# A change to a kernel

A Trainium2 kernel in raw Bass. Each change is traced through the code before it is run; then its result is given, and at the end why.

## The inputs

From the reference program:

~~~python
D_MODEL = 1024
BATCH = 1
SEQ = 512
DEPTH = 2
HEAD_DIM = 64
CHUNK = 64
MIX_HALF = D_MODEL // 2
N_EVEN = (DEPTH + 1) // 2
N_ODD = DEPTH // 2
NORM_EPS = 1e-6
RWKV_HEADS = MIX_HALF // HEAD_DIM
RWKV_DECAY_RANK = 64
RWKV_ICLR_RANK = 64
RWKV_GATE_RANK = 128
RWKV_IN = 3 * MIX_HALF + RWKV_DECAY_RANK + RWKV_ICLR_RANK + RWKV_GATE_RANK
RWKV_GN_EPS = 64e-5
RWKV_DECAY_SCALE = float(np.exp(-0.5))
GLA_HEADS = 4
GLA_DV = MIX_HALF // GLA_HEADS
GLA_DK = GLA_DV // 2
GLA_KEY = GLA_HEADS * GLA_DK
GLA_GATE_RANK = 16
GLA_GATE_NORM = 16.0
GLA_IN = 2 * GLA_KEY + MIX_HALF + GLA_GATE_RANK + MIX_HALF
HGRN_HEADS = 4
HGRN_DV = MIX_HALF // HGRN_HEADS
HGRN_DK = HGRN_DV // 2
HGRN_KEY = HGRN_HEADS * HGRN_DK
HGRN_IN = 2 * HGRN_KEY + 2 * MIX_HALF
SSD_HEADS = MIX_HALF // HEAD_DIM
SSD_GROUPS = 2
SSD_STATE = 64
SSD_CONV = 4
SSD_XBC = MIX_HALF + 2 * SSD_GROUPS * SSD_STATE
SSD_IN = MIX_HALF + SSD_XBC + SSD_HEADS
EVEN_IN = RWKV_IN + GLA_IN
ODD_IN = HGRN_IN + SSD_IN
~~~

The reference program's inputs, by name, type and shape:

~~~text
x: float32 [1, 512, 1024]
c: float32 [1, 1024]
norm_gain: float32 [2, 2, 1024]
w_ada: float32 [2, 1024, 6144]
b_ada: float32 [2, 6144]
w_in_even: float32 [1, 1024, 3344]
w_in_odd: float32 [1, 1024, 2824]
w_out: float32 [2, 1024, 1024]
a_mu: float32 [1, 1792]
a_w0: float32 [1, 512]
a_w_up: float32 [1, 64, 512]
a_a0: float32 [1, 512]
a_a_up: float32 [1, 64, 512]
a_g_up: float32 [1, 128, 512]
a_k_k: float32 [1, 512]
a_k_a: float32 [1, 512]
a_r_k: float32 [1, 8, 64]
a_ln_gain: float32 [1, 512]
a_ln_bias: float32 [1, 512]
b_alpha_up: float32 [1, 16, 256]
b_alpha_bias: float32 [1, 256]
b_norm_gain: float32 [1, 128]
c_lb: float32 [2, 256]
c_norm_gain: float32 [1, 128]
d_conv_w: float32 [1, 4, 768]
d_conv_b: float32 [1, 768]
d_dt_bias: float32 [1, 8]
d_a_log: float32 [1, 8]
d_skip: float32 [1, 8]
d_norm_gain: float32 [1, 512]
w_router: float32 [1024, 16]
router_bias: float32 [16]
w_gate: float32 [2, 16, 1024, 512]
w_up: float32 [2, 16, 1024, 512]
w_down: float32 [2, 16, 512, 1024]
final_gain: float32 [1024]
~~~

## The kernel

This version passes the check below. Parts that the changes do not touch are left out, as marked.

~~~python
from contextlib import ExitStack
import concourse.bass as bass
from concourse import mybir
F32 = mybir.dt.float32
I32 = mybir.dt.int32
ALU = mybir.AluOpType
ACT = mybir.ActivationFunctionType
AX_X = mybir.AxisListType.X
P = 128
D = 1024
T = 512
KD = D // P
# ... lines 13 to 31 left out
def lane_plan():
    runs = []
# ... lines 34 to 39 left out
    first = [run for run in runs if run[0] == 0]
# ... lines 41 to 51 left out
def load_plan(places):
    at = {phase: i for i, phase in enumerate(phase_order())}
# ... lines 54 to 67 left out
def columns():
    at = {}
# ... lines 70 to 107 left out
def trunk(nc, A, out):
# ... lines 109 to 111 left out
    PLAN = chunk_plan()
    with ExitStack() as ctx:
# ... lines 114 to 116 left out
        def sem(name):
            if name not in made:
                made[name] = ctx.enter_context(nc.semaphore(name))
            return made[name]
        PS = ctx.enter_context(nc.psum_tensor("banks", [P, 8, 512], F32))
        ring = sb("ring", RING * SLOT)
        xT_ = sb("x_features", KD * T)
        xT = xT_[:, :].rearrange("p (k t) -> p k t", t=T)
        h_ = sb("h_features", KD * T)
        h = h_[:, :].rearrange("p (k t) -> p k t", t=T)
        y_ = sb("y_features", KD * T)
        y = y_[:, :].rearrange("p (k t) -> p k t", t=T)
        work = sb("work", 20992)
        KEEP = 7168
# ... lines 131 to 135 left out
        LV = [1, 2, 4, 8, 16, 32, 64]
        lev_up = {hh: cst(P) for hh in LV}
# ... lines 138 to 140 left out
        pair64 = {hh: cst(2, 64) for hh in LV[:6]}
        mask_tmp = work[:, 19968:19968 + P]
        gain_row = cst(2, T)
# ... lines 144 to 151 left out
        alup = small(256)
# ... lines 153 to 195 left out
        def slot_w(kind, l, i):
            if kind == "in":
# ... lines 198 to 207 left out
        def first_src(i):
            return A["w_ada"][0].rearrange("(k p) n -> p k n", p=P)[:, 2 * i:2 * i + 2, 0:2048]
# ... lines 210 to 212 left out
        def w_src(key):
            kind, l, i = key
            if kind == "first":
                return first_src(i)
            if kind == "ada":
                return A["w_ada"][l].rearrange("(k p) n -> p k n", p=P)[:, :, i * 512:(i + 1) * 512]
            if kind == "out":
                return A["w_out"][l].rearrange("(k p) n -> p k n", p=P)[:, :, i * 512:(i + 1) * 512]
            w = (A["w_in_even"], A["w_in_odd"])[l][0].rearrange("(k p) n -> p k n", p=P)
# ... lines 222 to 256 left out
        both = both_padded[:, 0:NT, :]
# ... lines 258 to 282 left out
        before, _ = zone(work, while_sorting, mo_at[0])
# ... lines 284 to 291 left out
        ohf = before(2 * NT, HALF_ROWS)
        la, la_at = zone(work, KEEP, 20992)
        lq = la(2, T)
        lk = la(2, T)
# ... lines 296 to 307 stand in the diff
        kk_ = kz(4, T)
        vv = kz(4, T)
        wad = kz(T)
        gdp = kz(T)
# ... lines 312 to 339 left out
        zs = sz(4, T)
        xsF = sz(4, T)
        Bf = sz(T)
        Cp = sz(2, T)
# ... lines 344 to 352 left out
        Stm = alup.rearrange("p (a b) -> p a b", b=64)
        cva2 = [acc[:, 0, :], wup]
        cve2 = [acc[:, 1, :], gup]
        dt_rows = le[:, 0:T]
# ... lines 357 to 359 left out
        (Es_even, ec_even), (Es_odd, ec_odd) = pair(lA.rearrange("p a b -> p (a b)")), pair(lv.rearrange("p a b -> p (a b)"))
# ... lines 361 to 385 left out
        BLOCKS = [
            [(0, 256, 128, "q", 0), (0, 384, 128, "q", 1), (0, 0, 128, "shift", 12), (0, 128, 128, "shift", 13)]
            + [(1, 0, 128, "k", 0), (1, 128, 128, "k", 1), (1, 256, 16, "lora", 0)]
# ... lines 389 to 398 left out
        LOGS, SUMS, LEVELS = 0, 1, 2
        TILE_DECAYS = LEVELS + len(LV) + 1
        KEYS_TURNED = TILE_DECAYS + 1
        OUTPUTS = KEYS_TURNED + 1
        GATED = OUTPUTS + NT
# ... lines 404 to 411 left out
        CONV = [j for _, _, _, kind, j in BLOCKS[1] if kind == "conv"]
        def steps_after(l, n):
            return [step for step, block in enumerate(AFTER[l]) if block == n]
        AB = 2
# ... lines 416 to 423 left out
        lev_n = len(LV)
        def halves(ap, hh):
            v = ap.rearrange("p (n two h) -> p n two h", two=2, h=hh)
            return v[:, :, 0, :], v[:, :, 1, :]
# ... lines 428 to 455 left out
        UNITS = [("first", 0)] + [unit for n in range(27) for i in range(2) for unit in units_at(n, i)]
# ... lines 457 to 489 left out
        def _(sp):
            def load_half(i):
                if i in (GATE_HALVES, GATE_HALVES + 1):
                    sp.wait_ge(sem("proj_done"), NB[0])
                else:
                    sp.wait_ge(sem("unit_summed"), unit_done("half", i - 2) if i >= 2 else unit_done("first", 0))
                l, c = half_layer(i)
                sp.dma_start(half_place(i), A["w_ada"][l].rearrange("(k p) n -> p k n", p=P)
                             [:, :, c:c + 256]).then_inc(sem(f"half_loaded{i % 2}"), 16)
            def load_early(i):
# ... lines 500 to 503 left out
                sp.dma_start(early, A["w_ada"][0].rearrange("(k p) n -> p k n", p=P)
                             [:, :, i * 512:(i + 1) * 512]).then_inc(sem("early_loaded"), 16)
            def load(n):
# ... lines 507 to 510 left out
                if earlier:
                    kind, l, i = earlier[-1]
                    if kind == "first":
                        sp.wait_ge(sem("unit_summed"), i + 1)
                    elif kind == "ada":
                        sp.wait_ge(sem("unit_summed"), unit_done("piece", i))
                    elif kind == "in":
# ... lines 518 to 520 left out
                kind, l, i = PLAN[n]
                dst, src = first_place(i) if kind == "first" else ring_ap(PLAN[n]), w_src(PLAN[n])
                if kind == "in" and len(IN_PIECES[l][i]) == 2:
                    (_, w), (c2, w2) = IN_PIECES[l][i]
                    sp.dma_start(dst[:, :, w:w + w2], A["w_in_even"][0].rearrange("(k p) n -> p k n", p=P)
# ... lines 526 to 528 left out
            ws = [A["w_gate"], A["w_up"], A["w_down"]]
            halves_loaded = 0
            sp.dma_start(work[:, 0:4096].rearrange("p (a d) -> p a d", d=D),
                         A["x"][0].rearrange("(a p) d -> p a d", p=P)).then_inc(sem("x_loaded"), 16)
# ... lines 533 to 544 left out
            for l in range(DEPTH):
# ... lines 546 to 554 left out
                if l == DEPTH - 1:
                    sp.dma_start(gain_row.rearrange("p a b -> p (a b)"),
                                 A["final_gain"].unsqueeze(0).to_broadcast([P, D])).then_inc(sem("gain_loaded"), 16)
# ... lines 558 to 595 left out
        def _(pool):
            steps = [0]
            def link(ins):
                steps[0] += 1
                ins.then_inc(sem("pool_order"), 1)
                pool.wait_ge(sem("pool_order"), steps[0])
            def fill(ap, value):
                link(pool.memset(ap, value))
            def keep_where(ap, base, pattern, mult, cmp=ALU.is_ge, fill_value=0.0):
                link(pool.affine_select(out=ap, in_=ap, compare_op=cmp, fill=fill_value, base=base,
                                        pattern=pattern, channel_multiplier=mult))
            fill(ident, 0.0)
            keep_where(ident, 0, [[-1, P]], 1, ALU.not_equal, 1.0)
            fill(epsc[:, 0:1], EPS)
# ... lines 610 to 615 stand in the diff
            fill(headones, 1.0)
            hv = headones.rearrange("p (n h) -> p n h", h=64)
            keep_where(hv, 0, [[-64, 2], [0, 64]], 1)
            keep_where(hv, 63, [[64, 2], [0, 64]], -1)
            def diagonal(dst, src):
                for c in range(2):
                    cs = slice(64 * c, 64 * c + 64)
# ... lines 623 to 629 left out
            for hh in LV:
                for m, half, lo in ((lev_up[hh], 1, 0), (mask_tmp, 0, hh)):
                    if half == 0 and hh == 64:
                        continue
                    fill(m, 0.0)
                    v = m.rearrange("p (n two h) -> p n two h", two=2, h=hh)[:, :, half, :]
                    nb = P // (2 * hh)
                    fill(v, 1.0)
                    keep_where(v, -lo, [[-2 * hh, nb], [0, hh]], 1)
                    keep_where(v, lo + hh - 1, [[2 * hh, nb], [0, hh]], -1)
                    if hh < 64:
                        diagonal(pair64[hh][:, 1 - half, :], m)
            for m, c in ((reset64, 64), (reset128, 128)):
                fill(m, 1.0)
                fill(m.rearrange("p (n c) -> p n c", c=c)[:, :, 0:1], 0.0)
# ... lines 645 to 649 left out
            for place, run in enumerate(PLACES):
                for i, number in enumerate(place_numbers(*run)):
                    fill(place_of[:, i, place:place + 1], float(number))
            link(pool.iota(scratch_i[:, 0:E], pattern=[[-1, E]], base=0, channel_multiplier=0))
            link(pool.tensor_copy(first_two, scratch_i[:, 0:E]))
            fill(first_two[:, 0:1], 20000.0)
            fill(first_two[:, 1:2], 10000.0)
            pool.memset(idx_tok[:, :], 0).then_inc(sem("pool_const"), 1)
            for l in range(DEPTH):
# ... lines 659 to 678 left out
                for t in range(NT):
                    for k in range(2):
                        pool.indirect_dma_start(
                            cg[:, t * 2 + k, :], None, y_dram,
                            bass.IndirectOffsetOnAxis(ap=idx_dest[:, k * NT + t:k * NT + t + 1], axis=0))\
# ... lines 684 to 690 stand in the diff
            steps = [0]
            def link(ins):
                steps[0] += 1
                ins.then_inc(sem("act_order"), 1)
                act.wait_ge(sem("act_order"), steps[0])
# ... lines 696 to 700 left out
            act.dma_start(work[0:KD, 4096 + 2 * P:4096 + 3 * P], A["c"][0].rearrange("(k p) -> k p", p=P)).then_inc(sem("c_loaded"), 16)
            def rows_of(name):
                a = A[name]
# ... lines 704 to 712 left out
            act.wait_ge(sem("pool_const"), 1)
            act.wait_ge(sem("x_turned"), 1)
            sigmoid(cexp, PS[:, 5, 0:KD]).then_inc(sem("setup_exp"), 1)
# ... lines 716 to 722 stand in the diff
                act.activation(xT[:, k, :], PS[:, k % 4, :], ACT.Copy).then_inc(sem("x_copied"), 1)
            def late_parameters():
                act.dma_start(dtb, A["d_dt_bias"].to_broadcast([P, 8])).then_inc(sem("params_loaded"), 16)
                act.dma_start(alog, A["d_a_log"].to_broadcast([P, 8])).then_inc(sem("params_loaded"), 16)
                act.dma_start(rbias, A["router_bias"].unsqueeze(0).to_broadcast([P, E])).then_inc(sem("params_loaded"), 16)
                act.dma_start(rs_skip, A["d_skip"].to_broadcast([P, 8])).then_inc(sem("params_loaded"), 16)
# ... lines 729 to 750 left out
            def combine(l):
# ... lines 752 to 755 left out
                def squares(t):
                    act.wait_ge(sem("comb_added"), NT * l + t + 1)
                    if l < DEPTH - 1:
                        ts = slice(t * P, (t + 1) * P)
# ... lines 760 to 767 left out
                def scale_of(t):
                    ts = slice(t * P, (t + 1) * P)
# ... lines 770 to 788 left out
            def projections(l):
                for n, (c, c0, w, kind, j) in enumerate(BLOCKS[l]):
                    ps = PS[:, n % 2, :]
                    if kind in WITH_ACT:
                        act.wait_ge(sem("proj_done"), l * NB[0] + n + 1)
                        if kind == "shift":
                            ins = act.activation(shifted[j], ps, ACT.Copy, scale=omu[:, j:j + 1])
                        else:
                            ins = sigmoid({"gate": lgate, "f": lg, "z": zs if l else None}[kind][:, j, :], ps)
                        ins.then_inc(sem("proj_act"), 1)
                    if kind == "conv":
# ... lines 800 to 822 left out
            def attention(l, step):
                level = step - LEVELS
                if step == LOGS and l == 0:
                    act.wait_ge(sem("log_pre"), 1)
                    link(act.activation(le, le, ACT.Exp))
                    act.activation(le, le, ACT.Ln, bias=epsc[:, 3:4]).then_inc(sem("log_done"), 1)
# ... lines 829 to 831 left out
                elif step == SUMS or 0 <= level < lev_n - 1:
                    n = 0 if step == SUMS else level + 1
                    act.wait_ge(sem("lev_diff"), lev_n * l + n + 1)
                    act.activation(le, le, ACT.Exp).then_inc(sem("lev_exp"), 1)
                elif step == TILE_DECAYS:
                    act.wait_ge(sem("lev_ready"), (lev_n + 1) * (l + 1))
                    act.activation(le, lgf, ACT.Exp).then_inc(sem("tile_decay"), 1)
                    act.wait_ge(sem("end_keys"), 2 * l + 1)
                    act.activation(le, le, ACT.Exp).then_inc(sem("tile_decay"), 1)
                elif step >= GATED:
                    hd = step - GATED
                    act.wait_ge(sem("o_ready"), l + 1)
                    act.activation(lsq[:, hd, :], PS[:, AB + hd, :], ACT.Square).then_inc(sem("o_sq"), 1)
                    act.wait_ge(sem("o_ms"), 6 * l + hd + 1)
                    link(act.activation(lrms[:, hd, :], PS[:, 6 + l * (hd % 2), :], ACT.Ln, bias=epsc[:, 0:1], scale=1.0 / P))
                    act.activation(lrms[:, hd, :], lrms[:, hd, :], ACT.Exp, scale=-0.5).then_inc(sem("o_rstd"), 1)
            def f2(ap):
                return ap.rearrange("p a b -> p (a b)")
            def front(t, piece):
# ... lines 851 to 871 left out
                elif piece == 2:
                    act.wait_ge(sem("kk_ss"), t + 1)
                    link(act.activation(f2(b1), PS[:, 7, :], ACT.Ln, bias=epsc[:, 2:3]))
# ... lines 875 to 892 left out
            def rwkv():
# ... lines 894 to 900 left out
                for t in range(NT):
# ... lines 902 to 910 left out
                    act.activation(f2(SG[t % 2]), PS[:, 4, :], ACT.Copy).then_inc(sem("ys_copied"), 1)
# ... lines 912 to 917 left out
            def ssd_exp(t):
                b = 2 + 2 * (t % 2)
                act.wait_ge(sem("score_ready"), 3 * NT + t + 1)
                for hd in range(8):
                    ins = act.activation(Es2[t % 2][:, hd, :], PS[:, b + hd // 4, (hd % 4) * P:(hd % 4 + 1) * P], ACT.Relu,
                                         scale=-1.0, bias=cumc[:, t, hd:hd + 1])
# ... lines 924 to 1010 left out
        def _(pe):
            mm = nc.tensor.matmul
            tr = nc.tensor.transpose
            pe.wait_ge(sem("pool_const"), 1)
# ... lines 1015 to 1036 left out
            def first_sums(i):
                if i == 3:
                    pe.wait_ge(sem("half_loaded0"), 16)
                else:
                    arrived(pe, ("first", 0, i))
# ... lines 1042 to 1081 left out
            def projections(l):
                last = -1
                turning = []
                for n, (c, c0, w, kind, j) in enumerate(BLOCKS[l]):
# ... lines 1086 to 1088 left out
                    if kind == "lora":
                        pe.wait_ge(sem("second_piece_loaded"), 16)
                    if n >= 2:
                        pe.wait_ge(sem("proj_copied"), l * NB[0] + n - 1)
                    W = ring_ap(("in", l, c))
                    b = n % 2
                    if kind == "v":
# ... lines 1096 to 1105 stand in the diff
                            if n == 0:
                                pe.wait_ge(sem("h_ready"), KD * 2 * l + k + 1)
                            ins = mm(PS[0:w, b, :], lhsT=W[:, k, c0:c0 + w], rhs=h[:, k, :],
                                     start=(k == 0), stop=(k == KD - 1))
# ... lines 1110 to 1124 left out
                    if l == 0 and units_at(n, 1):
                        for unit in turning + units_at(n, 1):
                            (ada_turn if unit in turning else ada_sums)(unit)
                        turning = units_at(n, 1)
# ... lines 1129 to 1138 stand in the diff
                    at = (lev_n + 1) * l + step - LEVELS
# ... lines 1140 to 1149 stand in the diff
                    for t in range(2):
                        for j in range(2):
                            ins = tr(PS[:, 6, (2 * t + j) * P:(2 * t + j + 1) * P], lkp[:, j, t * P:(t + 1) * P], ident)
                    ins.then_inc(sem("kd_turned"), 1)
                elif OUTPUTS <= step < GATED:
                    t = step - OUTPUTS
                    if t == 0:
                        pe.wait_ge(sem("lev_merged"), (lev_n + 1) * (l + 1))
                    else:
                        pe.wait_ge(sem("ls_ready"), 6 * l + t)
                    for hd in range(4):
                        o = PS[:, AB + hd, t * P:(t + 1) * P]
# ... lines 1162 to 1168 stand in the diff
                        return
                    if t == 0:
                        pe.wait_ge(sem("kdT_ready"), l + 1)
                    for hd in range(4):
                        p0 = 64 * (hd % 2)
                        ins = mm(PS[p0:p0 + 64, 6, (hd // 2) * P:(hd // 2 + 1) * P], lhsT=kdT[:, t, hd * 64:hd * 64 + 64],
                                 rhs=lv[:, t, hd * P:(hd + 1) * P], start=True, stop=True)
                    if t == 0:
                        for j in range(2):
                            ins = tr(PS[:, 6, (2 + j) * P:(3 + j) * P], lkp[:, j, 2 * P:3 * P], ident)
                    ins.then_inc(sem("ls_ps"), 1)
                elif step >= GATED:
                    hd = step - GATED
                    pe.wait_ge(sem("o_sq"), 8 * l + hd + 1)
                    if hd > l:
                        pe.wait_ge(sem("o_rstd"), 6 * l + hd - l)
                    mm(PS[:, 6 + l * (hd % 2), :], lhsT=ones, rhs=lsq[:, hd, :], start=True, stop=True).then_inc(sem("o_ms"), 1)
            def f2(ap):
                return ap.rearrange("p a b -> p (a b)")
            def front(t, piece):
                ts = slice(t * P, (t + 1) * P)
                if piece == 0:
                    if t >= 2:
                        pe.wait_ge(sem("rwkv_done"), t - 1)
                    for j in range(4):
                        js = slice(j * P, (j + 1) * P)
# ... lines 1195 to 1197 left out
                elif piece == 1:
                    pe.wait_ge(sem("front_act"), 3 * t + 1)
                    for j in range(4):
                        js = slice(j * P, (j + 1) * P)
                        ins = mm(PS[:, 6, js], lhsT=gup[:, js], rhs=gdp[:, ts], start=True, stop=True)
                    ins.then_inc(sem("lora_done"), 1)
                elif piece == 2:
                    pe.wait_ge(sem("kk_sq"), t + 1)
                    mm(PS[:, 7, :], lhsT=headones, rhs=f2(B1[t % 2]), start=True, stop=True).then_inc(sem("kk_ss"), 1)
                elif piece == 5:
                    pe.wait_ge(sem("feat_ready"), t + 1)
                    mm(PS[:, 3, :], lhsT=headones, rhs=f2(B1[t % 2]), start=True, stop=True)\
# ... lines 1210 to 1217 left out
            def score(t, n):
# ... lines 1219 to 1226 left out
                for w, (lhs, rhs) in enumerate(pairs):
                    for j in range(4):
                        for c in range(2):
                            for q in range(2):
                                qs, cs = slice(64 * q, 64 * q + 64), slice(64 * c, 64 * c + 64)
# ... lines 1232 to 1277 left out
            def solve(t):
                def hs(q, j):
                    return slice((2 * j + q) * 64, (2 * j + q) * 64 + 64)
                def every():
                    return [(j, q, c) for j in range(4) for q in range(2) for c in range(2)]
                for j, q, c in every():
                    cs = slice(64 * c, 64 * c + 64)
                    mm(PS[cs, 2, (4 * q + j) * 64:(4 * q + j + 1) * 64], lhsT=unit(LP, q, j, c), rhs=Vt[cs, hs(q, j)],
                       start=True, stop=True)
                for j, q, c in every():
                    cs, qs = slice(64 * c, 64 * c + 64), slice(64 * q, 64 * q + 64)
# ... lines 1289 to 1293 left out
                for j, q, c in every():
                    cs, col = slice(64 * c, 64 * c + 64), (4 * q + j) * 64
# ... lines 1296 to 1301 left out
                for c in range(2):
                    cs = slice(64 * c, 64 * c + 64)
                    pe.wait_ge(sem("st_done"), 2 * t + c + 1)
                    for j in range(4):
                        for q in range(2):
                            qs = slice(64 * q, 64 * q + 64)
# ... lines 1308 to 1310 left out
                    for j in range(4):
                        for q in range(2):
                            qs, hq = slice(64 * q, 64 * q + 64), hs(q, j)
                            mm(PS[qs, 4, j * P + 64 * c:j * P + 64 * c + 64], lhsT=ST[qs, j, :], rhs=rho[qs, j, cs],
                               start=True, stop=True)
                    for j in range(4):
                        for q in range(2):
                            qs, hq = slice(64 * q, 64 * q + 64), hs(q, j)
# ... lines 1319 to 1321 left out
                    for j in range(4):
                        for q in range(2):
                            qs, hq = slice(64 * q, 64 * q + 64), hs(q, j)
# ... lines 1325 to 1327 left out
                    for j in range(4):
                        for q in range(2):
                            qs, hq = slice(64 * q, 64 * q + 64), hs(q, j)
# ... lines 1331 to 1335 left out
            def head_sums(t, n):
                pe.wait_ge(sem("gn_in"), 2 * t + n + 1)
                mm(PS[:, 7, :], lhsT=headones, rhs=f2((CS, EB)[n][t % 2]), start=True, stop=True)\
                    .then_inc(sem("gn_sum"), 1)
            def rwkv():
                pe.wait_ge(sem("pool_const"), 2)
# ... lines 1342 to 1419 left out
            def outproj_half(l):
                pe.wait_ge(sem("yhalf"), 2)
                for n in range(KD):
# ... lines 1423 to 1429 left out
                    W = ring_ap(("out", l, n // 4))
# ... lines 1431 to 1436 left out
            def outproj(l):
                pe.wait_ge(sem("mix_done"), l + 1)
                inner = KD - 4 * l
                for n in range(KD):
# ... lines 1441 to 1444 left out
                    W = ring_ap(("out", l, n // 4))
# ... lines 1446 to 1449 left out
            def experts(l):
# ... lines 1451 to 1501 left out
                def weights(part, r):
# ... lines 1503 to 1505 left out
                    for lane, places in enumerate(in_lanes):
                        for i, place in enumerate(places[0:HALF_ROWS // width]):
# ... lines 1508 to 1511 left out
                            parts.append((slice(p0, p0 + width), home_w(home, part)))
# ... lines 1513 to 1559 left out
                with pe.Fori(0, passes) as it:
                    def again(part):
# ... lines 1562 to 1564 left out
                        return [(slice(HALF_ROWS * lane, HALF_ROWS * lane + HALF_ROWS), home_w(home, part))
# ... lines 1566 to 1621 left out
        def _(dve):
            steps = {}
            def link(ins):
                signal(ins, "dve_order")
# ... lines 1626 to 1629 left out
            def tt(out, a, b, op):
                return dve.tensor_tensor(out, a, b, op)
# ... lines 1632 to 1635 left out
            def f2(ap):
                return ap.rearrange("p a b -> p (a b)")
# ... lines 1638 to 1651 left out
            def parameters():
                dve.wait_ge(sem("x_turned"), KD + 2)
                n1 = sum(n for _, n in ROWS1)
                link(dve.tensor_copy(prm[:, 0, 0:n1], PS[:, 4, 0:n1]))
                link(dve.tensor_copy(prm[:, 1, :], PS[:, 4, P:2 * P]))
                link(tsc(negw0, prm_col("a_w0", 0, 4), -1.0, ALU.mult))
# ... lines 1658 to 1664 stand in the diff
            def scale_gain(l, place):
                c = 8 + 24 * place
                return stt(amul[:, l, place, :], mod[:, l, c:c + 8], 1.0,
# ... lines 1668 to 1687 left out
            def projections(l):
                for n, (c, c0, w, kind, j) in enumerate(BLOCKS[l]):
                    ps = PS[:, n % 2, :]
                    if kind in WITH_ACT:
                        dve.wait_ge(sem("proj_act"), act_blocks(l, n + 1))
                    dve.wait_ge(sem("proj_done"), l * NB[0] + n + 1)
                    if kind == "shift":
                        o = shifted[j]
                        ins = stt(o[:, 1:T], ps[:, 0:T - 1], prm_col("a_mu", j), o[:, 1:T], ALU.mult, ALU.add)
                    elif kind == "q":
                        ins = tsc(lq[:, j, :], ps, 0.125 if l == 0 else 1.0, ALU.mult)
                    elif kind == "k":
                        ins = dve.tensor_copy(lk[:, j, :], ps)
# ... lines 1701 to 1707 stand in the diff
                        ins = tt(zs[:, j, :], zs[:, j, :], ps, ALU.mult)
                    elif kind == "f":
                        link(tsc(lg[:, j, :], lg[:, j, :], omlb[:, j:j + 1], ALU.mult, lb[:, j:j + 1], ALU.add))
                        ins = tsc(lk[:, j, :], lg[:, j, :], -1.0, ALU.mult, 1.0, ALU.add)
                    elif kind == "dt":
                        ins = dve.tensor_copy(dt_rows, ps)
                    elif kind == "conv":
# ... lines 1715 to 1717 left out
                        link(tsc(cva, ps, cw[3], ALU.mult, prm_col("d_conv_b", j), ALU.add))
                        for tap in (2, 1):
                            s = 3 - tap
                            link(stt(cva[:, s:T], ps[:, 0:T - s], cw[tap], cva[:, s:T], ALU.mult, ALU.add))
                        ins = stt(cva[:, 3:T], ps[:, 0:T - 3], cw[0], cva[:, 3:T], ALU.mult, ALU.add)
                    signal(ins, "proj_copied")
                    if kind == "conv" and i:
# ... lines 1725 to 1748 left out
            def attention(l, step):
                if step == LOGS and l == 0:
                    dve.wait_ge(sem("pool_const"), 2)
                    dve.wait_ge(sem("alpha_ready"), 1)
                    for j in range(2):
# ... lines 1754 to 1760 stand in the diff
                    level(l, step - LEVELS)
                elif step == TILE_DECAYS:
                    tile_decays(l)
                elif step == KEYS_TURNED:
                    dve.wait_ge(sem("kd_turned"), l + 1)
                    signal(dve.tensor_copy(f2(lq)[:, 0:512], PS[:, 6, :]), "kdT_ready")
# ... lines 1767 to 1770 left out
            def diff(l, n):
                hh = LV[n]
                lo, hi = halves(lgf, hh)
                ref = lo[:, :, hh - 1:hh]
                m = 1024 // (2 * hh)
                refb = ref.to_broadcast([P, m, hh])
                eq = le[:, 0:512].rearrange("p (n h) -> p n h", h=hh)
                ek = le[:, 512:1024].rearrange("p (n h) -> p n h", h=hh)
                link(tt(eq, hi, refb, ALU.subtract))
                signal(tt(ek, refb, lo, ALU.subtract), "lev_diff")
# ... lines 1781 to 1794 stand in the diff
                ps = PS[:, AB:AB + NT, :].rearrange("p a (b c) -> p (a b) c", c=P)
                if n == 0:
                    signal(tt(lA, ps, bc(ident, 16, 1), ALU.mult), "lev_merged")
                else:
                    signal(dve.copy_predicated(lA, bc(mask, 16, 1).bitcast(I32), ps), "lev_merged")
            def decay_sums(l):
                dve.wait_ge(sem("log_done"), l + 1)
                if l == 0:
                    link(stt(lgf, lgf, 0.0, le, ALU.min, ALU.subtract))
# ... lines 1804 to 1815 stand in the diff
                if n < lev_n:
                    products(l, n)
                if n + 1 < lev_n:
# ... lines 1819 to 1828 stand in the diff
                          ALU.subtract), "end_keys")
                dve.wait_ge(sem("tile_decay"), 2 * l + 2)
                signal(tt(f2(lkp), f2(lk), le, ALU.mult), "end_keys")
            def state(l, t):
                dve.wait_ge(sem("ls_ps"), 3 * l + t + 1)
                if t == 0:
                    link(dve.tensor_copy(f2(lq)[:, 512:768], PS[:, 6, 256:512]))
                for j in range(2):
                    ps = PS[:, 6, j * P:(j + 1) * P]
                    if t == 0:
                        ins = dve.tensor_copy(lS[:, j, :], ps)
                    else:
                        ins = stt(lS[:, j, :], lS[:, j, :], ebl[:, j, t:t + 1], ps, ALU.mult, ALU.add)
# ... lines 1842 to 1844 left out
            def gated(l, hd):
                if l == 0 and hd == 0:
                    dve.wait_ge(sem("unit_summed"), FIRST_LAYER_UNITS + 3)
                gain = prm_col(("b_norm_gain", "c_norm_gain")[l])
                dve.wait_ge(sem("o_rstd"), 6 * l + hd + 1)
                link(stt(lsq[:, hd, :], PS[:, AB + hd, :], gain, lrms[:, hd, :], ALU.mult, ALU.mult))
                ins = tt(y[:, 4 * (1 - l) + hd, :], lsq[:, hd, :], lgate[:, hd, :], ALU.mult)
                if hd < 3 or l:
# ... lines 1853 to 1857 left out
            def front(t, piece):
                ts = slice(t * P, (t + 1) * P)
# ... lines 1860 to 1865 left out
                elif piece == 1:
                    dve.wait_ge(sem("front_act"), 3 * t + 1)
                    link(dve.tensor_tensor_scan(f2(cs), reset64, f2(sg), 0.0, ALU.mult, ALU.add))
# ... lines 1869 to 1907 left out
            def inversion(t):
                for n in range(5):
                    if n < 2:
                        score_copy(t, n + 1)
                    for q in range(2):
                        dve.wait_ge(sem("p_ready"), 10 * t + 2 * n + q + 1)
                        signal(dve.copy_predicated(four(TTm[:, q, :]), bc(pair64[LV[n + 1]], 4, 2).bitcast(I32),
# ... lines 1915 to 1920 left out
            def states(t):
                for c in range(2):
                    po = 64 * c
                    cs = slice(po, po + 64)
# ... lines 1925 to 1931 left out
            def head_norm(t, n):
                ts = slice(t * P, (t + 1) * P)
# ... lines 1934 to 1939 left out
                elif n == 1:
                    dve.wait_ge(sem("gn_sum"), 2 * t + 1)
                    link(stt(f2(cs), PS[:, 7, :], -1.0 / 64, f2(cs), ALU.mult, ALU.add))
# ... lines 1943 to 1950 left out
            def rwkv():
                link(dve.memset(zero_row, 0.0))
                signal(dve.memset(f2(ST), 0.0), "st_done")
# ... lines 1954 to 1977 left out
            def lower_bounds():
                c0, c1 = prm_col("c_lb", 0, 2), prm_col("c_lb", 2, 2)
                link(tt(lbt[:, 0:2], c0, c1, ALU.max))
                link(tt(lbt[:, 4:6], c0, lbt[:, 0:2], ALU.subtract))
# ... lines 1982 to 1992 left out
            def ssd_steps():
                dve.wait_ge(sem("turns"), NT + 1)
                link(tt(dt, PS[:, 7, 0:32].rearrange("p (a b) -> p a b", b=8), bc(dtb, NT, 1), ALU.add))
                signal(stt(f2(dz), f2(dt), -1.0, f2(dt), ALU.mult, ALU.min), "setup_step")
            def ssd_decays():
                dve.wait_ge(sem("setup_exp"), 4)
                link(tsc(f2(dz2), f2(dz), 2.0, ALU.add))
                link(dve.reciprocal(f2(dz2), f2(dz2)))
                link(tt(f2(dz), f2(dz), f2(dz2), ALU.mult))
                link(tt(f2(dz2), f2(dz), f2(dz), ALU.mult))
                terms = [2.0 / (2 * i + 1) for i in range(9)]
                link(tsc(f2(dpl), f2(dz2), terms[8], ALU.mult, terms[7], ALU.add))
                for i in range(6, -1, -1):
                    link(tt(f2(dpl), f2(dpl), f2(dz2), ALU.mult))
                    link(tsc(f2(dpl), f2(dpl), terms[i], ALU.add))
                link(tt(f2(dpl), f2(dpl), f2(dz), ALU.mult))
                link(stt(f2(dt), f2(dt), 0.0, f2(dpl), ALU.max, ALU.add))
# ... lines 2010 to 2015 left out
            def ssd_scores(t):
# ... lines 2017 to 2022 left out
                for g in range(2):
                    gp = slice(64 * g, 64 * g + 64)
# ... lines 2025 to 2029 left out
            def ssd_state(t):
                dve.wait_ge(sem("st_ps"), 2 * NT + t + 1)
                ps = PS[:, 6, 0:256].rearrange("p (a b) -> p a b", b=64)
                now, after = Sst2[t % 2], Sst2[(t + 1) % 2]
                if t == 0:
                    signal(dve.tensor_copy(after, ps), "ls_ready")
                else:
                    for g in range(2):
                        gp = slice(64 * g, 64 * g + 64)
                        link(tt(Stm[gp], now[gp], ec2[t % 2][gp, 4 * g:4 * g + 4, P - 1:P].to_broadcast([64, 4, 64]),
                                ALU.mult))
                    signal(tt(after, Stm, ps, ALU.add), "ls_ready")
            def ssd(step):
                if step == SSD_TURNS:
                    dve.wait_ge(sem("turns"), NT + 2)
                    link(dve.tensor_copy(f2(Bt), PS[:, 6, :]))
                    signal(tt(CBm2[0], PS[:, 7, :].rearrange("p (a b) -> p a b", b=P), bc(upper, 4, 1), ALU.mult),
                           "ssd_inputs")
                elif step == SSD_FIRST:
                    dve.wait_ge(sem("turns"), NT + 3)
                    signal(dve.tensor_copy(f2(cumc), PS[:, 7, 0:32]), "ssd_inputs")
                    link(tt(CBm2[1], PS[:, 6, :].rearrange("p (a b) -> p a b", b=P), bc(upper, 4, 1), ALU.mult))
# ... lines 2052 to 2058 stand in the diff
                    ts = slice(t * P, (t + 1) * P)
                    if t + 1 < NT:
                        ssd_state(t)
                    dve.wait_ge(sem("y1_ready"), NT + t + 1)
# ... lines 2063 to 2102 left out
            def choose(l):
# ... lines 2104 to 2149 left out
                def f2(ap):
                    return ap.rearrange("p a b -> p (a b)")
# ... lines 2152 to 2173 left out
                link(tt(cmp8, f2(placed).unsqueeze(2).to_broadcast([P, NT * E, 8]), bc(mult9[:, 1:9], NT * E, 1), ALU.is_ge))
                link(dve.tensor_reduce(f2(qq), cmp8, AX_X, ALU.add))
# ... lines 2176 to 2183 left out
                link(tt(ohr, bc(iota128[:, 0:HALF_ROWS], 2 * NT, 1),
                        f2(selr).unsqueeze(2).to_broadcast([P, 2 * NT, HALF_ROWS]), ALU.is_equal))
                ohb2 = ohb.rearrange("p n two b -> p n (two b)")
                by_lane = iota48.rearrange("p (b two) -> p two b", two=2)
                link(tt(ohb, bc(by_lane, 2 * NT, 1),
                        f2(selb).unsqueeze(2).unsqueeze(3).to_broadcast([P, 2 * NT, 2, MAX_BLOCKS]), ALU.is_equal))
# ... lines 2190 to 2203 left out
                link(dve.tensor_copy(idx_dest[:, :], f2(destf)))
                dve.wait_ge(sem("rank_ready"), 2 * l + 2)
                signal(dve.tensor_copy(idx_tok[:, 1:MAX_BLOCKS], PS[:, 6, 1:MAX_BLOCKS]), "rows_known")
            def experts(l):
# ... lines 2208 to 2215 left out
                def one_round(r, between=None):
# ... lines 2217 to 2226 left out
                    for s in range(2):
                        half = slice(s * 256, s * 256 + 256)
# ... lines 2229 to 2241 left out
                def weigh(t):
                    dve.wait_ge(sem("scaled"), (NT + 1) * l + t + 2)
                    c0, c1 = cg[:, 2 * t, :], cg[:, 2 * t + 1, :]
                    return stt(c0, c1, gk[:, 1, t:t + 1], c0, ALU.mult, ALU.add)
                if l == DEPTH - 1:
                    dve.wait_ge(sem("gain_loaded"), 16)
                    def normed(t):
                        dve.wait_ge(sem("rstd_ready"), 2 * DEPTH + t + 1)
                        c0 = cg[:, 2 * t, :]
                        signal(stt(c0, c0, row_scale[:, t:t + 1], gain_row.rearrange("p a b -> p (a b)"), ALU.mult,
                                   ALU.mult), "combined")
                    for t in range(NT):
                        link(weigh(t))
                        dve.wait_ge(sem("comb_turned"), (NT + 1) * l + t + 2)
                        c0 = cg[:, 2 * t, :]
# ... lines 2257 to 2308 left out
~~~

## The check

Each version is built for the chip and then run in the instruction-level simulator with its race detector on. The run must end, and the outputs must be finite and agree with the reference within bounds. A version can fail by a data race, a semaphore race, a deadlock, NaN or inf, wrong values, a read of memory that it has not written, or a refusal by the build. The simulator fills memory that was never written with NaN and refuses most reads of bytes that still belong to an earlier tile.

## Change 1, to the kernel above

~~~diff
--- before.py
+++ after.py
@@ -296,12 +296,12 @@
         lg = la(2, T)
         lv = la(NT, 512)
         lgate = la(4, T)
-        lqp = la(4, T)
+        lsq = la(4, T)
+        lqp = lsq[:, 0:2, :]
         lkp = la(2, T)
         lA = la(16, P)
         le = la(1024)
         lS = la(2, P)
-        lsq = lqp
         lrms = work[:, KEEP:KEEP + 4 * T].rearrange("p (a b) -> p a b", b=T)
         kz, _ = zone(work, 0, KEEP)
         rr = kz(4, T)
@@ -610,6 +610,7 @@
             fill(epsc[:, 1:2], GN_EPS)
             fill(epsc[:, 2:3], 1e-12)
             fill(epsc[:, 3:4], 1.0)
+            fill(alup, 0.0)
             pool.memset(ones, 1.0).then_inc(sem("pool_const"), 1)
             fill(upper, 1.0)
             keep_where(upper, 0, [[1, P]], -1)
@@ -684,7 +685,6 @@
                             .then_inc(sem(f"expert_rows{t}"), 16)
                 if l == 0:
                     pool.wait_ge(sem("comb_added"), NT)
-                    pool.memset(lqp.rearrange("p a b -> p (a b)"), 0.0).then_inc(sem("pool_const"), 1)
                     pool.memset(lgate.rearrange("p a b -> p (a b)"), 0.0).then_inc(sem("pool_const"), 1)
         @block.scalar
         def _(act):
@@ -716,7 +716,8 @@
             act.dma_start(wup[0:64, :], A["a_w_up"][0]).then_inc(sem("params_loaded"), 16)
             act.dma_start(wup[64:128, :], A["a_a_up"][0]).then_inc(sem("params_loaded"), 16)
             act.dma_start(gup, A["a_g_up"][0]).then_inc(sem("params_loaded"), 16)
-            act.dma_start(alup[0:16, :], A["b_alpha_up"][0]).then_inc(sem("params_loaded"), 16)
+            for g in range(4):
+                act.dma_start(alup[32 * g:32 * g + 16, :], A["b_alpha_up"][0]).then_inc(sem("params_loaded"), 16)
             act.dma_start(wr[:, 0:KD, :], A["w_router"].rearrange("(k p) e -> p k e", p=P)).then_inc(sem("params_loaded"), 16)
             for k in range(KD):
                 act.wait_ge(sem("x_turned"), k + 2)
@@ -1096,10 +1097,10 @@
                         for k in range(KD):
                             ins = mm(PS[:, b, :], lhsT=h[:, k, j * P:(j + 1) * P], rhs=W[:, k, 0:512],
                                      start=(k == 0), stop=(k == KD - 1))
-                    elif kind == "dt":
+                    elif kind in ("dt", "lora"):
                         for k in range(KD):
                             g = k % 4
-                            ins = mm(PS[32 * g:32 * g + 32, b, :], lhsT=W[:, k, c0:c0 + w], rhs=h[:, k, :],
+                            ins = mm(PS[32 * g:32 * g + w, b, :], lhsT=W[:, k, c0:c0 + w], rhs=h[:, k, :],
                                      start=(k < 4), stop=(k >= 4))
                     else:
                         for k in range(KD):
@@ -1129,10 +1130,10 @@
             def attention(l, step):
                 kdT = lq.rearrange("p a b -> p (a b)").rearrange("p (t c) -> p t c", c=256)
                 if step == LOGS and l == 0:
-                    pe.wait_ge(sem("params_loaded"), 16 * 9)
+                    pe.wait_ge(sem("params_loaded"), 16 * 12)
                     pe.wait_ge(sem("proj_copied"), 7)
                     for j in range(2):
-                        ins = mm(PS[:, AB + j, :], lhsT=alup[0:16, j * P:(j + 1) * P], rhs=le[0:16, 0:T],
+                        ins = mm(PS[:, AB + j, :], lhsT=alup[:, j * P:(j + 1) * P], rhs=le[:, 0:T],
                                  start=True, stop=True)
                     ins.then_inc(sem("alpha_ready"), 1)
                 elif LEVELS <= step < TILE_DECAYS:
@@ -1140,10 +1141,17 @@
                     pe.wait_ge(sem("lev_ready"), at + 1)
                     if at:
                         pe.wait_ge(sem("lev_merged"), at)
+                    reach = 0 if step == LEVELS else LV[step - LEVELS - 1]
                     for t in range(NT):
-                        for hd in range(4):
-                            ins = mm(PS[:, AB + t, hd * P:(hd + 1) * P], lhsT=lkp[:, hd // 2, t * P:(t + 1) * P],
-                                     rhs=lqp[:, hd, t * P:(t + 1) * P], start=True, stop=True)
+                        for j in range(2):
+                            for keys in range(2 if reach < 64 else 1):
+                                first = 0 if not reach else 64 * keys if reach < 64 else 64
+                                at, queries = t * P + 64 * keys, slice(t * P + first, (t + 1) * P if not reach else t * P + first + 64)
+                                for par in range(2):
+                                    pp = slice(64 * par, 64 * par + 64)
+                                    c = (2 * j + par) * P
+                                    ins = mm(PS[64 * keys:64 * keys + 64, AB + t, c + queries.start - t * P:c + queries.stop - t * P],
+                                             lhsT=lkp[pp, j, at:at + 64], rhs=lqp[pp, j, queries], start=True, stop=True)
                     ins.then_inc(sem("lev_scored"), 1)
                 elif step == KEYS_TURNED:
                     pe.wait_ge(sem("end_keys"), 2 * l + 2)
@@ -1162,7 +1170,8 @@
                         ins = mm(o, lhsT=lv[:, t, hd * P:(hd + 1) * P], rhs=lA[:, 4 * t + hd, :],
                                  start=True, stop=(t == 0))
                         if t:
-                            ins = mm(o, lhsT=lS[:, hd // 2, :], rhs=lqp[:, hd, t * P:(t + 1) * P],
+                            pp = slice(64 * (hd % 2), 64 * (hd % 2) + 64)
+                            ins = mm(o, lhsT=lS[pp, hd // 2, :], rhs=lqp[pp, hd // 2, t * P:(t + 1) * P],
                                      start=False, stop=True)
                     if t == NT - 1:
                         ins.then_inc(sem("o_ready"), 1)
@@ -1658,7 +1667,7 @@
                 link(tsc(nega0, prm_col("a_a0", 0, 4), -1.0, ALU.mult))
                 link(tsc(omu, prm_col("a_mu", 0, 14), -1.0, ALU.mult, 1.0, ALU.add))
             def late_parameters():
-                dve.wait_ge(sem("params_loaded"), 16 * 9)
+                dve.wait_ge(sem("params_loaded"), 16 * 12)
                 for par in range(2):
                     pp = slice(64 * par, 64 * par + 64)
                     link(dve.tensor_copy(skipc[pp, :], rs_skip[pp, par:8:2]))
@@ -1701,7 +1710,7 @@
                     elif kind == "v":
                         ins = dve.tensor_copy(lv[:, j, :], ps)
                     elif kind == "lora":
-                        ins = dve.tensor_copy(le[0:16, 0:T], ps[0:16, :])
+                        ins = dve.tensor_copy(le[:, 0:T], ps)
                     elif kind == "gate":
                         ins = tt(lgate[:, j, :], lgate[:, j, :], ps, ALU.mult)
                     elif kind == "z":
@@ -1754,7 +1763,7 @@
                         link(tsc(lg[:, j, :], PS[:, AB + j, :], prm_col("b_alpha_bias", j), ALU.add))
                     signal(stt(le, lgf, -1.0, lgf, ALU.mult, ALU.min), "log_pre")
                 elif step == LOGS:
-                    dve.wait_ge(sem("pool_const"), 3)
+                    pass
                 elif step == SUMS:
                     decay_sums(l)
                 elif step < TILE_DECAYS:
@@ -1781,14 +1790,9 @@
             def products(l, n):
                 hh = LV[n]
                 dve.wait_ge(sem("lev_exp"), lev_n * l + n + 1)
-                eq = le[:, 0:512].rearrange("p (t n h) -> p t n h", t=2, h=hh)
+                eq = le[:, 0:512].rearrange("p (n h) -> p n h", h=hh)
                 ek = le[:, 512:1024].rearrange("p (n h) -> p n h", h=hh)
-                for par in range(2):
-                    pp = slice(64 * par, 64 * par + 64)
-                    for t2 in range(2):
-                        q_hi = halves(lq[pp, t2, :], hh)[1]
-                        o_hi = halves(lqp[pp, 2 * t2 + par, :], hh)[1]
-                        link(tt(o_hi, q_hi, eq[pp, t2], ALU.mult))
+                link(tt(halves(f2(lqp), hh)[1], halves(f2(lq), hh)[1], eq, ALU.mult))
                 signal(tt(halves(f2(lkp), hh)[0], halves(f2(lk), hh)[0], ek, ALU.mult), "lev_ready")
             def merge(l, n, mask):
                 dve.wait_ge(sem("lev_scored"), (lev_n + 1) * l + n + 1)
@@ -1804,12 +1808,8 @@
                     link(tsc(lgf, lgf, 1.0 / 16, ALU.mult))
                 for j in range(2):
                     link(dve.tensor_tensor_scan(lg[:, j, :], reset128, lg[:, j, :], 0.0, ALU.mult, ALU.add))
-                if l == 0:
-                    link(dve.memset(f2(lqp), 0.0))
                 diff(l, 0)
-                for par in range(2):
-                    pp = slice(64 * par, 64 * par + 64)
-                    link(dve.tensor_copy(lqp[pp, par::2, :], lq[pp]))
+                link(dve.tensor_copy(lqp, lq))
                 signal(dve.tensor_copy(lkp, lk), "lev_ready")
             def level(l, n):
                 merge(l, n, lev_up[LV[n - 1]] if n else None)
@@ -1819,10 +1819,7 @@
                     diff(l, n + 1)
             def tile_decays(l):
                 dve.wait_ge(sem("tile_decay"), 2 * l + 1)
-                le2 = le.rearrange("p (a b) -> p a b", b=T)
-                for par in range(2):
-                    pp = slice(64 * par, 64 * par + 64)
-                    link(tt(lqp[pp, par::2, :], lq[pp], le2[pp], ALU.mult))
+                link(tt(f2(lqp), f2(lq), le, ALU.mult))
                 link(dve.tensor_copy(ebl, le.rearrange("p (a t s) -> p a t s", a=2, s=P)[:, :, :, P - 1]))
                 b3 = lgf.rearrange("p (n s) -> p n s", s=P)
                 signal(tt(le.rearrange("p (n s) -> p n s", s=P), b3[:, :, P - 1:P].to_broadcast([P, 8, P]), b3,
@@ -2052,7 +2049,7 @@
                     dve.wait_ge(sem("xs_copied"), 1)
                     ssd_tile(0)
                     ssd_tile(1)
-                    dve.wait_ge(sem("pool_const"), 4)
+                    dve.wait_ge(sem("pool_const"), 3)
                     ssd_scores(0)
                 elif step < SSD_GATED:
                     t = step - SSD_TILES
~~~

### Trace

1. The diff, hunk by hunk.
   - Zone: `lsq = la(4, T)`, and `lqp` becomes `lsq[:, 0:2, :]`, two chunks instead of four.
   - Pool: adds `fill(alup, 0.0)` and drops the `lqp` memset with its `pool_const` increment.
   - ACT: four DMAs of `b_alpha_up` into partitions 32g..32g+15 (`params_loaded` +48).
   - PE projections: "lora" joins "dt"; output is `PS[32*g:32*g + w, b, :]`.
   - PE attention: `params_loaded` 16*12, alpha product over 128 rows, scores in 64-row pieces, state product over 64 rows.
   - DVE: wait 16*12, 128-row `lora` copy, no wait at layer 1's LOGS, unsplit `lqp` writes, SSD wait 3.

2. Does the zone move? Elements from KEEP=7168: lq 8192, lk 9216, lg 10240, lv 12288, lgate 14336, lsq 16384, lkp 17408, lA 19456, le 20480, lS 20736 (end offsets). The old `lqp` held the same 2048, so nothing moves and no space is added. `mask_tmp` is 19968..20096, while `le[:, 0:T]` is 19456..19968, so the wider copy does not touch it.

3. Is `alup` zero before the DMAs land? `fill` goes through `link`, so Pool waits for it before `pool.memset(ones, 1.0).then_inc(sem("pool_const"), 1)`. ACT has `act.wait_ge(sem("pool_const"), 1)` ahead of the `alup` DMAs. That wait closes it. `fill` and `alup` both exist by then.

4. Does 12 match? Visible DMAs: two for `wup`, `gup`, formerly one `alup`, `wr`, and four in `late_parameters`: 9 before, now 3 more, 12. Both printed waits ask for 192, the full total, so no partial mix of completions can satisfy them. Other waits on this semaphore, if any, are in left-out lines.

5. Lora, block index n=6, b=0, w=16. k=0 writes partitions 0..15 with start, k=1 writes 32..47, k=2 64..79, k=3 96..111; k=4..7 accumulate on the same four. The Trainium skill's PSUM page clears bits per bank and written quadrant, so the four groups, each in its own quadrant, do not clear one another. The path loses the `h_ready` wait, but that was only for n == 0.
   For "dt" the passing slice was 32 rows with `w` weight columns; a matmul needs these equal, so w is 32 and that output is unchanged.

6. Partitions 16..31 of each quadrant are not written by lora. Does `dve.tensor_copy(le[:, 0:T], ps)` then read NaN? Bank 0 was last used by block 4, `(1, 0, 128, "k", 0)`, with 128 rows. It left finite data, and start clears bits, not data. `le` therefore holds finite rows, which meet zero rows of `alup`. Live rows give the sum over g of partial(g) times the same `alup`, which is the whole projection. `proj_copied` 7 covers block 6 before PE reads `le`; DVE overwrites `le` only after `alpha_ready`. The values hold.

7. Are the scores the right heads? Head hd=2j+par sits in chunk j at partitions 64*par: the old code copied `lq[pp]` into `lqp[pp, par::2]` and paired it with `lkp[:, hd // 2]`. New: `lkp[pp, j, ...]` with `lqp[pp, j, ...]` into column (2j+par)*P. The zeros of the old padding are no longer contracted. Both operands start on partition 0 or 64 together.

8. Trips of the level loop.
   - First, step=LEVELS, reach 0: keys 0 and 1, first=0, all 128 queries; output rows 64*keys, columns c..c+128. The whole bank is written, and merge multiplies by `ident`.
   - Middle, n=4, reach=8: keys=1 gives first=64, at=tP+64, queries tP+64..tP+128, output rows 64..127 and columns c+64..c+128. `lev_up[8]` pairs keys and queries inside a 16-block, which lies in one 64-block.
   - Last, n=7, reach=64: keys=0 only, first=64, rows 0..63, columns c+64..c+128. `lev_up[64]` has ones where p is 0..63 and the column is in the upper half: exactly that block.
   `copy_predicated` also reads unwritten blocks, but they hold finite scores from earlier trips and are masked out.

9. `at` is reassigned inside the loop. The two waits that use it come earlier, the increment after does not use it, and it is recomputed on each call. Harmless.

10. par 0 and par 1 write one bank and quadrant from row tiles 0 and 64, back to back. The PSUM page warns that two TensorE writes from different row tiles into one bank and quadrant can collide on silicon. Does this fail here? The columns are disjoint, and the same engine issues both in order. The printed head of the passing `score` also loops over `qs` and `cs`, but its matmul is left out, so that does not settle it. The Trainium skill does not say whether the simulator reports this case. It stays the main risk.

11. Products: `halves(f2(lqp), hh)[1]` is [128, 512/hh, hh]. `eq` is `le[:, 0:512]` with n=512/hh, in the order `diff` writes it. `f2` of the two-chunk slice is contiguous. Only the upper query halves are refreshed; the mask selects only those. `link` completes the write before the signal with `lkp`.

12. Can DVE overwrite `lqp` under PE? `level` calls `merge` first, which waits on `lev_scored` for trip n+1, then `products`. Level 7's merge precedes `tile_decays`. The product there reads `lq` before KEYS_TURNED reuses it; it is linked on the same engine.

13. State: `lS[pp, hd // 2, :]` matches the state matmul's `PS[p0:p0 + 64, 6, (hd // 2) * P...]`. The accumulating matmul directly follows its start in bank AB+hd, and its rows overlap the full-row matmul. ACT writes `lsq` only after `o_ready`, on the last use of `lqp`. Chunks 2 and 3 of `lsq` are written by Square before they are read.

14. `pool_const`: ones 1, idx_tok 2, lgate now 3. The SSD wait goes from 4 to 3, so it still covers `lgate`. The dropped layer-1 wait guarded only the removed memset; DVE now writes all of `lqp` in `decay_sums` itself. Whether a left-out line still asks for 4 cannot be seen; a printed one does not.

15. Weighing: the removed zeros are replaced by contracting only the head's own 64 partitions, and counts 12 and 3 agree with the printed increments. The riskiest new access is the row-tile pair writing one bank, ordered only by the PE queue; after it, the 128-row PSUM read of lora, closed by block 4's full write of bank 0. No printed line leads to a failure, so the forecast is a pass, with a bank conflict as the likeliest alternative.

Verdict before the run: it passes the check (chance of passing: 82 in 100).

### Result

The version failed with a data race.

~~~text
PsumBankConflict: PSUM bank conflict (core 0): PE WRITE(banks) and the earlier PE WRITE(banks) both use PSUM bank 2, partitions 0-31, and nothing orders them: the earlier instruction is PE instruction #258 and engine PE is only synchronized with PE instructions through #231. PSUM collision: two Tensor Engine matmuls from different row tiles (stationary operands at SBUF partitions 0 and 64, tiling mode 64x64) write the same PSUM bank quadrant (partitions 0-63 and 0-63) without ordering. The PE array runs different row tiles of one tiling mode concurrently; on trn2 this is NRT error 1004 (PSUM_COLLISION) at 4 or more fp32 columns per matmul and silently wrong sums at 1-2 columns.
Prior Instruction I-2880 :  PE Matmult wait:S[lev_ready]>=1 out=[dt.float32@banks_set+1024:[[4096, 64], [1, 128]]] in=[dt.float32@work_set+14336:[[20992, 64], [1, 128]], dt.float32@work_set+16384:[[20992, 64], [1, 64]]] start_tensor_calc=True stop_tensor_calc=True tile_size=(64, 64) tile_position=(0, 0) 
Current Instruction I-2881 :  PE Matmult out=[dt.float32@banks_set+1152:[[4096, 64], [1, 128]]] in=[dt.float32@work_set+1357824:[[20992, 64], [1, 128]], dt.float32@work_set+1359872:[[20992, 64], [1, 64]]] start_tensor_calc=True stop_tensor_calc=True tile_size=(64, 64) tile_position=(64, 0) 
~~~

## Trying a fix

Step 10 found it: I-2880 is `par` 0 (tile position (0, 0)), I-2881 `par` 1 ((64, 0)); both write bank 2, `AB + t` at `t` 0. Bank `AB + 2 * j + par` separates the row tiles without an added wait; `lA`'s reader must follow.

~~~diff
--- before.py
+++ after.py
@@ -1150,6 +1150,5 @@
                                 for par in range(2):
                                     pp = slice(64 * par, 64 * par + 64)
-                                    c = (2 * j + par) * P
-                                    ins = mm(PS[64 * keys:64 * keys + 64, AB + t, c + queries.start - t * P:c + queries.stop - t * P],
+                                    ins = mm(PS[64 * keys:64 * keys + 64, AB + 2 * j + par, queries],
                                              lhsT=lkp[pp, j, at:at + 64], rhs=lqp[pp, j, queries], start=True, stop=True)
                     ins.then_inc(sem("lev_scored"), 1)
@@ -1168,5 +1167,5 @@
                     for hd in range(4):
                         o = PS[:, AB + hd, t * P:(t + 1) * P]
-                        ins = mm(o, lhsT=lv[:, t, hd * P:(hd + 1) * P], rhs=lA[:, 4 * t + hd, :],
+                        ins = mm(o, lhsT=lv[:, t, hd * P:(hd + 1) * P], rhs=lA[:, NT * hd + t, :],
                                  start=True, stop=(t == 0))
                         if t:
~~~

Each score bank now has one head, hence one row tile. Four heads and four `t` fill the same four banks, so `merge` keeps its shape and its uniform masks; `lA` becomes head-major, as the output product now reads it. The state products already keep one row tile per bank. Counts and space stay. The remaining risks are an unprinted reader of `lA` and a fault in lora or state that this stop hid; a pass is likely. Chance of passing: 85 in 100.

The patched version passed the check.

The run confirms that one head per bank, with `lA` read in the same order, satisfies the check; the patched version was not run on a chip. The patch cures the fault: the two row tiles no longer share a score bank. It adds no wait and gives up no part of the change, only the old tile-major order of `lA`. No hunk was tested alone.

## Why change 1 failed

The PSUM page gives the rule: writes from different row tiles of one tiling mode need synchronization when they share a bank and quadrant. Before the change each score product contracted all 128 partitions against the zero-padded `lqp`, so only one row tile existed. The fault is not only the simulator's: the page measured the error on trn2 at 4 or more fp32 columns, and these products write 64 or 128.

The trace in hindsight. Step 10 reached the right pair and the right page warning, then let it go: "The columns are disjoint, and the same engine issues both in order." Neither protects. The PSUM page counts by bank and quadrant and leaves synchronization between row tiles to software. The TensorE page says that tiles in distinct row groups run concurrently, starting about 4 ns apart, although their ends follow program order.

The printed `lhsT=lkp[pp, j, at:at + 64]`, with one `AB + t` for both values of `par`, settled it before the run. Step 15 repeated the error with "ordered only by the PE queue" and "No printed line leads to a failure".

Step 13's state product holds: besides the full-row products, each bank `AB + hd` receives products from only one 64-row tile, so no two different 64-row tiles meet in a bank there. The patched version keeps that slice. The counts 12 and 3 hold as well.

To carry over. When a matmul is split into contractions on different row tiles, such as partitions 0-63 and 64-127, check that products from different row tiles of one tiling mode do not write the same PSUM bank and quadrant without synchronization; disjoint columns and issue order on TensorE do not separate them.
